# Deeper score look-ahead and a fourth probability buffer in the attention pipeline, with scaling placed ahead of the transposed-probability copies on the Scalar and Vector engines

A Trainium2 kernel in raw Bass, reviewed for correctness before it was run.

## The reference

~~~python
import functools
import jax, jax.numpy as jnp
from jax import lax
import numpy as np
D_MODEL = 1024
BATCH = 1
SEQ = 1024
DEPTH = 1
DEC_BATCH = 1
DEC_SEQ = 64
PAST_LEN = 512
CHUNK = 64
Q_BLOCK = 128
H_FOX = 8
HD_FOX = 64
D_FOX = H_FOX * HD_FOX
D_CONV = 512
CONV_WIDTH = 31
CONV_STATE = CONV_WIDTH - 1
H_MEM = 4
HD_MEM = 128
D_MEM = H_MEM * HD_MEM
N_MEM = 256
N_BRANCH = 3
PEER_HEADS = 8
PEER_NKEYS = 128
PEER_N = PEER_NKEYS * PEER_NKEYS
PEER_DK = 256
PEER_TOPK = 16
PEER_TOK_BLOCK = 128
EPS = 1e-6
OFF_Q = 0
OFF_K = OFF_Q + D_FOX
OFF_V = OFF_K + D_FOX
OFF_F = OFF_V + D_FOX
OFF_GLU = OFF_F + H_FOX
OFF_MQ = OFF_GLU + 2 * D_CONV
OFF_G = OFF_MQ + D_MEM
IN_COLS = OFF_G + N_BRANCH * D_MODEL
kernel_name = 'fox_conformer_memory_peer_stream_step'
def rmsnorm(x, w):
    xf = x.astype(jnp.float32)
    xf = xf * lax.rsqrt(jnp.mean(xf * xf, axis=-1, keepdims=True) + EPS)
    return (xf * w.astype(jnp.float32)).astype(x.dtype)
def layernorm(x, w, b):
    xf = x.astype(jnp.float32)
    mu = jnp.mean(xf, axis=-1, keepdims=True)
    xc = xf - mu
    var = jnp.mean(xc * xc, axis=-1, keepdims=True)
    out = xc * lax.rsqrt(var + EPS) * w.astype(jnp.float32) + b.astype(jnp.float32)
    return out.astype(x.dtype)
def project_in(x, norm_w, w_in, b_f):
    N, T = x.shape[:2]
    z = rmsnorm(x, norm_w) @ w_in
    q = z[..., OFF_Q:OFF_K].reshape(N, T, H_FOX, HD_FOX)
    k = z[..., OFF_K:OFF_V].reshape(N, T, H_FOX, HD_FOX)
    v = z[..., OFF_V:OFF_F].reshape(N, T, H_FOX, HD_FOX)
    logf = jax.nn.log_sigmoid((z[..., OFF_F:OFF_GLU] + b_f).astype(jnp.float32))
    glu = z[..., OFF_GLU:OFF_MQ]
    a = glu[..., :D_CONV] * jax.nn.sigmoid(glu[..., D_CONV:])
    mq = z[..., OFF_MQ:OFF_G].reshape(N, T, H_MEM, HD_MEM)
    gates = jax.nn.sigmoid(z[..., OFF_G:].reshape(N, T, N_BRANCH, D_MODEL))
    return q, k, v, logf, a, mq, gates
def fox_block(qb, k, v, q_term, k_term, q_pos, k_pos):
    s = jnp.einsum('nqhd,nkhd->nhqk', qb, k).astype(jnp.float32) * (HD_FOX ** -0.5)
    bias = jnp.swapaxes(q_term, 1, 2)[..., :, None] + jnp.swapaxes(k_term, 1, 2)[..., None, :]
    mask = k_pos[None, :] <= q_pos[:, None]
    s = jnp.where(mask, s + bias, -jnp.inf)
    p = jax.nn.softmax(s, axis=-1).astype(v.dtype)
    return jnp.einsum('nhqk,nkhd->nqhd', p, v)
def fox_prompt(q, k, v, logf):
    N, T = q.shape[:2]
    c = jnp.cumsum(logf, axis=1)
    nb = T // Q_BLOCK
    pos = jnp.arange(T)
    qb = jnp.swapaxes(q.reshape(N, nb, Q_BLOCK, H_FOX, HD_FOX), 0, 1)
    cb = jnp.swapaxes(c.reshape(N, nb, Q_BLOCK, H_FOX), 0, 1)
    pb = pos.reshape(nb, Q_BLOCK)
    out = lax.map(lambda blk: fox_block(blk[0], k, v, blk[1], -c, blk[2], pos), (qb, cb, pb))
    return jnp.swapaxes(out, 0, 1).reshape(N, T, H_FOX, HD_FOX)
def fox_sample(q, k, v, logf, ck, cv, clogf):
    P = ck.shape[1]
    S = q.shape[1]
    clogf = clogf.astype(jnp.float32)
    cnew = jnp.cumsum(logf, axis=1)
    suffix = lax.cumsum(clogf, axis=1, reverse=True) - clogf
    k_term = jnp.concatenate([suffix, -cnew], axis=1)
    keys = jnp.concatenate([ck.astype(k.dtype), k], axis=1)
    vals = jnp.concatenate([cv.astype(v.dtype), v], axis=1)
    return fox_block(q, keys, vals, cnew, k_term, P + jnp.arange(S), jnp.arange(P + S))
def conv_branch(a, hist, w_dw, b_dw, ln_w, ln_b, w_o):
    full = jnp.concatenate([hist.astype(a.dtype), a], axis=1)
    y = lax.conv_general_dilated(full, w_dw[:, None, :], window_strides=(1,), padding='VALID',
                                 dimension_numbers=('NWC', 'WIO', 'NWC'),
                                 feature_group_count=D_CONV) + b_dw
    y = jax.nn.silu(layernorm(y, ln_w, ln_b))
    return y @ w_o, full[:, -CONV_STATE:]
def mem_kv(mem, norm_w, w_kv, k_norm_w):
    N, M = mem.shape[:2]
    m = rmsnorm(mem, norm_w) @ w_kv
    mk = rmsnorm(m[..., :D_MEM].reshape(N, M, H_MEM, HD_MEM), k_norm_w)
    mv = m[..., D_MEM:].reshape(N, M, H_MEM, HD_MEM)
    return mk, mv
def mem_branch(mq, mk, mv, w_o):
    N, T = mq.shape[:2]
    s = jnp.einsum('nqhd,nkhd->nhqk', mq, mk.astype(mq.dtype)).astype(jnp.float32) * (HD_MEM ** -0.5)
    p = jax.nn.softmax(s, axis=-1).astype(mq.dtype)
    o = jnp.einsum('nhqk,nkhd->nqhd', p, mv.astype(mq.dtype))
    return o.reshape(N, T, D_MEM) @ w_o
def peer(h, w_q, keys1, keys2, u, v):
    N, T, D = h.shape
    n = N * T
    nb = -(-n // PEER_TOK_BLOCK)
    flat = jnp.pad(h.reshape(n, D), ((0, nb * PEER_TOK_BLOCK - n), (0, 0)))
    def block(xb):
        B = xb.shape[0]
        q = (xb @ w_q).reshape(B, PEER_HEADS, 2, PEER_DK // 2)
        s1 = jnp.einsum('bhd,hkd->bhk', q[:, :, 0], keys1).astype(jnp.float32)
        s2 = jnp.einsum('bhd,hkd->bhk', q[:, :, 1], keys2).astype(jnp.float32)
        v1, i1 = lax.top_k(s1, PEER_TOPK)
        v2, i2 = lax.top_k(s2, PEER_TOPK)
        cand = (v1[..., :, None] + v2[..., None, :]).reshape(B, PEER_HEADS, PEER_TOPK * PEER_TOPK)
        cidx = (i1[..., :, None] * PEER_NKEYS + i2[..., None, :]).reshape(B, PEER_HEADS, PEER_TOPK * PEER_TOPK)
        top, pos = lax.top_k(cand, PEER_TOPK)
        idx = jnp.take_along_axis(cidx, pos, axis=-1)
        g = jax.nn.softmax(top, axis=-1).astype(xb.dtype)
        ue = u[idx]
        ve = v[idx]
        act = jax.nn.gelu(jnp.einsum('bd,bhkd->bhk', xb, ue), approximate=False)
        return jnp.einsum('bhk,bhkd->bd', g * act, ve)
    out = lax.map(block, flat.reshape(nb, PEER_TOK_BLOCK, D))
    return out.reshape(nb * PEER_TOK_BLOCK, D)[:n].reshape(N, T, D)
def layer(x, conv_hist, mk, mv, fox_fn, w):
    N, T = x.shape[:2]
    q, k, v, logf, a, mq, gates = project_in(x, w['norm1'], w['w_in'], w['b_f'])
    q = rmsnorm(q, w['fox_qn'])
    k = rmsnorm(k, w['fox_kn'])
    o_fox = fox_fn(q, k, v, logf).reshape(N, T, D_FOX) @ w['w_fox_o']
    o_conv, conv_state = conv_branch(a, conv_hist, w['w_dw'], w['b_dw'], w['ln_w'], w['ln_b'], w['w_conv_o'])
    o_mem = mem_branch(rmsnorm(mq, w['mem_qn']), mk, mv, w['w_mem_o'])
    merged = gates[:, :, 0] * o_fox + gates[:, :, 1] * o_conv + gates[:, :, 2] * o_mem
    x = x + merged @ w['w_out']
    x = x + peer(rmsnorm(x, w['norm2']), w['pq'], w['pk1'], w['pk2'], w['pu'], w['pv'])
    return x, k, v, logf, conv_state
def setup_inputs(seed: int = 0) -> dict:
    key = jax.random.key(seed)
    ks = iter(jax.random.split(key, 40))
    def nrm(shape, scale):
        return jax.random.normal(next(ks), shape, jnp.float32) * scale
    def gain(shape):
        return 1.0 + nrm(shape, 0.05)
    L = DEPTH
    return {
        'x_prompt': nrm((BATCH, SEQ, D_MODEL), 1.0),
        'x_sample': nrm((DEC_BATCH, DEC_SEQ, D_MODEL), 1.0),
        'mem_prompt': nrm((BATCH, N_MEM, D_MODEL), 1.0),
        'cache_fox_k': nrm((L, DEC_BATCH, PAST_LEN, H_FOX, HD_FOX), 1.0),
        'cache_fox_v': nrm((L, DEC_BATCH, PAST_LEN, H_FOX, HD_FOX), 1.0),
        'cache_fox_logf': jax.nn.log_sigmoid(2.5 + nrm((L, DEC_BATCH, PAST_LEN, H_FOX), 0.5)),
        'cache_conv': nrm((L, DEC_BATCH, CONV_STATE, D_CONV), 0.5),
        'cache_mem_k': nrm((L, DEC_BATCH, N_MEM, H_MEM, HD_MEM), 1.0),
        'cache_mem_v': nrm((L, DEC_BATCH, N_MEM, H_MEM, HD_MEM), 1.0),
        'norm1_w': gain((L, D_MODEL)),
        'w_in': nrm((L, D_MODEL, IN_COLS), D_MODEL ** -0.5),
        'b_forget': 2.5 + nrm((L, H_FOX), 0.5),
        'fox_q_norm': gain((L, HD_FOX)),
        'fox_k_norm': gain((L, HD_FOX)),
        'w_fox_o': nrm((L, D_FOX, D_MODEL), D_FOX ** -0.5),
        'w_dw': nrm((L, CONV_WIDTH, D_CONV), CONV_WIDTH ** -0.5),
        'b_dw': nrm((L, D_CONV), 0.02),
        'conv_ln_w': gain((L, D_CONV)),
        'conv_ln_b': nrm((L, D_CONV), 0.02),
        'w_conv_o': nrm((L, D_CONV, D_MODEL), D_CONV ** -0.5),
        'mem_norm_w': gain((L, D_MODEL)),
        'w_mem_kv': nrm((L, D_MODEL, 2 * D_MEM), D_MODEL ** -0.5),
        'mem_q_norm': gain((L, HD_MEM)),
        'mem_k_norm': gain((L, HD_MEM)),
        'w_mem_o': nrm((L, D_MEM, D_MODEL), D_MEM ** -0.5),
        'w_out': nrm((L, D_MODEL, D_MODEL), D_MODEL ** -0.5),
        'norm2_w': gain((L, D_MODEL)),
        'peer_w_q': nrm((L, D_MODEL, PEER_HEADS * PEER_DK), D_MODEL ** -0.5),
        'peer_keys1': nrm((L, PEER_HEADS, PEER_NKEYS, PEER_DK // 2), (PEER_DK // 2) ** -0.5),
        'peer_keys2': nrm((L, PEER_HEADS, PEER_NKEYS, PEER_DK // 2), (PEER_DK // 2) ** -0.5),
        'peer_u': nrm((L, PEER_N, D_MODEL), D_MODEL ** -0.5),
        'peer_v': nrm((L, PEER_N, D_MODEL), 0.3),
    }
def reference(x_prompt, x_sample, mem_prompt, cache_fox_k, cache_fox_v, cache_fox_logf, cache_conv,
              cache_mem_k, cache_mem_v, norm1_w, w_in, b_forget, fox_q_norm, fox_k_norm, w_fox_o,
              w_dw, b_dw, conv_ln_w, conv_ln_b, w_conv_o, mem_norm_w, w_mem_kv, mem_q_norm, mem_k_norm,
              w_mem_o, w_out, norm2_w, peer_w_q, peer_keys1, peer_keys2, peer_u, peer_v):
    xp = x_prompt
    xs = x_sample
    pk, pv, pf, pc, pmk, pmv = [], [], [], [], [], []
    sk, sv, sf, sc = [], [], [], []
    for l in range(DEPTH):
        w = dict(norm1=norm1_w[l], w_in=w_in[l], b_f=b_forget[l], fox_qn=fox_q_norm[l], fox_kn=fox_k_norm[l],
                 w_fox_o=w_fox_o[l], w_dw=w_dw[l], b_dw=b_dw[l], ln_w=conv_ln_w[l], ln_b=conv_ln_b[l],
                 w_conv_o=w_conv_o[l], mem_qn=mem_q_norm[l], w_mem_o=w_mem_o[l], w_out=w_out[l],
                 norm2=norm2_w[l], pq=peer_w_q[l], pk1=peer_keys1[l], pk2=peer_keys2[l],
                 pu=peer_u[l], pv=peer_v[l])
        mk_p, mv_p = mem_kv(mem_prompt, mem_norm_w[l], w_mem_kv[l], mem_k_norm[l])
        hist0 = jnp.zeros((xp.shape[0], CONV_STATE, D_CONV), xp.dtype)
        xp, k_p, v_p, f_p, c_p = layer(xp, hist0, mk_p, mv_p, fox_prompt, w)
        pk.append(k_p); pv.append(v_p); pf.append(f_p); pc.append(c_p); pmk.append(mk_p); pmv.append(mv_p)
        fox_s = functools.partial(fox_sample, ck=cache_fox_k[l], cv=cache_fox_v[l], clogf=cache_fox_logf[l])
        xs, k_s, v_s, f_s, c_s = layer(xs, cache_conv[l], cache_mem_k[l], cache_mem_v[l], fox_s, w)
        sk.append(k_s); sv.append(v_s); sf.append(f_s); sc.append(c_s)
    return (xp, xs,
            jnp.stack(pk), jnp.stack(pv), jnp.stack(pf), jnp.stack(pc), jnp.stack(pmk), jnp.stack(pmv),
            jnp.stack(sk), jnp.stack(sv), jnp.stack(sf), jnp.stack(sc))
_drawn_inputs = setup_inputs
def setup_inputs(seed=0):
    import zlib
    import numpy as np
    out = dict(_drawn_inputs(seed))
    spreads = {}
    factors = {'cache_fox_logf': 21.532,
     'fox_q_norm': 4.113,
     'b_dw': 2.803,
     'conv_ln_b': 4.258,
     'mem_q_norm': 7.335}
    for name, (base, spread) in spreads.items():
        noise = np.random.default_rng([zlib.crc32(name.encode()), seed]).standard_normal(out[name].shape)
        drawn = base * np.exp(spread * noise) if base else spread * noise
        out[name] = __import__('jax').numpy.asarray(drawn.astype(out[name].dtype))
    for name, factor in factors.items():
        out[name] = (out[name] * factor).astype(out[name].dtype)
    return out
~~~

## The kernel before

This version passed the check below.

Parts that the change does not touch are left out, as marked.

~~~python
from contextlib import ExitStack
import concourse.bass as bass
from concourse import mybir
F32 = mybir.dt.float32
F32R = mybir.dt.float32r
U32 = mybir.dt.uint32
ALU = mybir.AluOpType
ACT = mybir.ActivationFunctionType
AX = mybir.AxisListType.X
P = 128
D = 1024
KC = D // P
SEQ = 1024
NT = SEQ // P
SAM = 64
SAMPLE = NT
PAST = 512
TOK = SEQ + P
HF, DF = 8, 64
HM, DM = 4, 128
NMEM = 256
DC = 512
CT = DC // P
CW = 31
HIST = CW - 1
NH, NK, TOPK = 8, 128, 16
EPS = 1e-6
MASKED = -1e30
LOWEST = -3.4e38
C_GLU = 3 * HF * DF + HF
C_MQ = C_GLU + 2 * DC
C_G = C_MQ + HM * DM
GATES = 3 * D
S0 = 1
BANK = 512
CONV_OUT = SEQ + HIST + SAM
# ... lines 37 to 50 left out
class Phase:
# ... lines 52 to 59 left out
    def sb(self, name, shape, dt=F32):
        return self.stack.enter_context(self.nc.sbuf_tensor(f"{self.tag}_{name}", shape, dt, side=self.side))
    def banks(self, name, n):
        return self.stack.enter_context(self.nc.psum_tensor(f"{self.tag}_{name}_ps", [P, n, BANK], F32))
    def sem(self, name, start=S0):
        sem = self.nc.alloc_semaphore(name=f"{self.tag}_{name}")
# ... lines 66 to 75 left out
class Lent:
# ... lines 77 to 82 left out
    def sb(self, name, shape, dt=F32):
        return self.stack.enter_context(self.nc.sbuf_tensor(name, shape, dt, side=self.side))
V_NORM1, V_MEMNORM, V_LNW, V_LNB, V_BDW, V_ROWS = 0, 8, 16, 20, 24, 28
TILE_ROWS = [P] * NT + [SAM]
SPANS = ((0, BANK), (BANK, BANK), (SEQ, SAM))
IN_CHUNKS = ("g0", "mk", "g1", "mv", "ga", "gb", "g2", "g3", "g4", "v", "g5", "q", "k", "mq")
NORMS = {"mk": DM, "q": DF, "k": DF, "mq": DM}
TURN_LAG = 2
Y_STORES = (("g3", 4), ("g4", 4), ("v", 5), ("g5", 6))
CACHED_RING = 3
# ... lines 93 to 116 left out
def front(nc, io, scr, c, head_qT, head_kT):
    groups = front_groups()
    NB, XS, MEMS = 4, NT + 1 + NMEM // P, NMEM // P
# ... lines 120 to 123 left out
    ROW_RING = 3
    with Phase(nc, "front") as p:
# ... lines 126 to 133 left out
        with nc.sbuf_tensor("front_mem_T_upper", [P, KC, NMEM], F32R) as mh, nc.sbuf_tensor("front_mem_T_lower", [P, KC, NMEM], F32R) as ml:
# ... lines 135 to 178 left out
        CACHED = PAST // P + MEMS
        mem_x = io["mem_prompt"][0].rearrange("(t p) d -> t p d", p=P)
        x_p = io["x_prompt"][0].rearrange("(t p) d -> t p d", p=P)
        by_rows = lambda name: io[name].rearrange("l b (t p) h d -> (l b t) p (h d)", p=P)
        sample_rows = lambda name: io[name][0, 0].rearrange("t h d -> t (h d)")
        mem_k, mem_v = by_rows("mem_k_prompt"), by_rows("mem_v_prompt")
        k_p, v_p = by_rows("fox_k_prompt"), by_rows("fox_v_prompt")
# ... lines 186 to 199 left out
        with nc.Block() as block:
            @block.sync
            def _(sp):
# ... lines 203 to 205 left out
                def load_w(ci):
                    name = IN_CHUNKS[ci]
                    if ci:
                        sp.wait_ge(s_wl, S0 + KC * ci)
                    src = (io["w_mem_kv"][0, :, (name == "mv") * BANK:((name == "mv") + 1) * BANK] if name in ("mk", "mv")
                           else io["w_in"][0, :, column[name]:column[name] + BANK])
                    for k in range(KC):
                        sp.dma_start(raw[:, k, :], src[k * P:(k + 1) * P, :]).then_inc(s_raw[k], 16)
                def load_cached(i):
                    if i < PAST // P:
                        src = io["cache_fox_k"][0, 0, i * P:(i + 1) * P].rearrange("t h d -> t (h d)")
                    else:
                        src = io["cache_mem_k"][0, 0, (i - PAST // P) * P:(i - PAST // P + 1) * P].rearrange("t h d -> t (h d)")
                    sp.dma_start(cached[:, i % CACHED_RING, :], src).then_inc(s_cache[i % CACHED_RING], 16)
                sp.dma_start(x[0][:], x_p[0]).then_inc(s_x[0], 16)
                sp.dma_start(rows[0:CW, 1, :], io["w_dw"][0]).then_inc(s_dw, 16)
                sp.dma_start(rows[0:HIST, 2, :], io["cache_conv"][0, 0]).then_inc(s_dw, 16)
                sp.dma_start(x[1][:], x_p[1]).then_inc(s_x[1], 16)
                load_w(0)
                for name, src in (("mk", "mem_k_norm"), ("q", "fox_q_norm"), ("k", "fox_k_norm"), ("mq", "mem_q_norm")):
                    sp.dma_start(gains[name][:], io[src][0].partition_broadcast(P)).then_inc(s_gain, 16)
                sp.dma_start(past[:], io["cache_fox_logf"][0, 0].rearrange("(t p) h -> p t h", p=P)).then_inc(s_past, 16)
                sp.dma_start(bias[:], io["b_forget"][0].rearrange("(h o) -> h o", o=1)).then_inc(s_bias, 16)
# ... lines 229 to 232 left out
                def store(g):
                    if g.kind in ("copy", "gate"):
                        b = g.by_act % ROW_RING
                        sp.wait_ge(s_kept, S0 + g.kept + 1)
                        if g.chunk == "mv":
                            dst = mem_v[g.at]
                        elif g.chunk == "v":
                            dst = v_s if g.at == SAMPLE else v_p[g.at]
                        else:
                            n = int(g.chunk[1])
                            dst = scr["gates"][g.at, 0:g.rows, n * BANK:(n + 1) * BANK]
                        sp.dma_start(dst, kept[0:g.rows, b, :]).then_inc(s_kout[b], 16)
                    elif g.chunk in ("k", "mk"):
                        sp.wait_ge(s_norm, S0 + g.norm + 1)
                        dst = mem_k[g.at] if g.chunk == "mk" else k_s if g.at == SAMPLE else k_p[g.at]
                        sp.dma_start(dst, rows[0:g.rows, g.norm % ROW_RING, :]).then_inc(s_nout[g.norm % ROW_RING], 16)
                def store_turned(ti, dst, n, halves):
                    sp.wait_ge(s_turnk, S0 + ti + 1)
                    if halves:
                        for k in range(2):
                            sp.dma_start(dst[k::2].rearrange("h d t -> d h t"), stage[k * DF:(k + 1) * DF, ti % 2, :, 0:n]).then_inc(s_tout[ti % 2], 16)
                    else:
                        for k in range(2):
                            sp.dma_start(dst[2 * k:2 * k + 2].rearrange("h d t -> d h t"), stage[:, ti % 2, 2 * k:2 * k + 2, 0:n]).then_inc(s_tout[ti % 2], 16)
                def store_norm_turned(g):
                    t0 = g.at * P
                    if g.chunk == "mk":
                        dst = scr["mkT"][0, :, :, t0:t0 + P]
                    elif g.chunk == "mq":
                        dst = scr["mqT"][:, :, t0:t0 + g.rows]
                    elif g.chunk == "q":
                        dst = scr["qT"][:, 0:DF, t0:t0 + g.rows]
                    else:
                        at = SEQ + PAST if g.at == SAMPLE else t0
                        dst = scr["kT"][:, 0:DF, at:at + g.rows]
                    store_turned(turn_index[g.i], dst, g.rows, g.chunk in ("q", "k"))
                def store_past():
                    sp.wait_ge(s_pkey, S0 + 1)
# ... lines 271 to 357 left out
            def _(pe):
# ... lines 359 to 413 left out
                def turn_cached(i):
                    ti, src = MEMS + i, cached[:, i % CACHED_RING, :]
                    pe.wait_ge(s_cache[i % CACHED_RING], S0 + 16 * (i // CACHED_RING + 1))
                    pe.wait_ge(s_turnk, S0 + ti - 1)
                    for h in range(CT):
                        ins = pe.transpose(pT[:, turned_of(ti), h * P:(h + 1) * P], src[:, h * P:(h + 1) * P], c.ident[:])
                    ins.then_inc(s_turn, 1)
                for xi in range(2):
# ... lines 422 to 461 left out
            def _(act):
# ... lines 463 to 469 left out
                def upper(xi):
# ... lines 471 to 473 left out
                    if xi + 2 < XS:
                        o = xi + 2
                        src = mem_x[o - NT - 1] if o > NT else x_p[o] if o < NT else io["x_sample"][0]
                        act.dma_start(x[o % 2][0:rows_of(o), :], src).then_inc(s_x[o % 2], 16)
                    for k in range(KC):
                        ins = act.activation(turned_x(xi, "upper")[:, k, :], pT[:, 2 * (xi % 2) + k // 4, k % 4 * P:k % 4 * P + n], ACT.Copy,
                                             scale=c.vec[:, v0 + k:v0 + k + 1])
                    ins.then_inc(s_xh, 1)
                    if xi + 2 < XS:
                        square(xi + 2)
                def take(g):
# ... lines 485 to 494 left out
                    elif g.kind in ("copy", "gate"):
# ... lines 496 to 498 left out
                        if r >= ROW_RING:
                            act.wait_ge(s_kout[r % ROW_RING], S0 + 16 * (r // ROW_RING))
                        act.activation(kept[0:g.rows, r % ROW_RING, :], pC[0:g.rows, bank, :], ACT.Sigmoid if g.kind == "gate" else ACT.Copy)\
                           .then_inc(s_kept, 1)
                    elif g.kind == "ga":
                        t0, n = SPANS[g.at]
                        at = 2 * HIST + SEQ if g.at == 2 else HIST + t0
                        act.activation(aT[:, g.j, at:at + n], pC[:, bank, 0:n], ACT.Copy).then_inc(s_kept, 1)
                    elif g.kind == "gb":
                        _, n = SPANS[g.at]
# ... lines 509 to 518 left out
                def keep_turned(ti, n):
                    act.wait_ge(s_turn, S0 + ti + 1)
                    if ti >= 2:
                        act.wait_ge(s_tout[ti % 2], S0 + 32 * (ti // 2))
                    act.activation(stage[:, ti % 2, :, 0:n], pT[:, turned_of(ti), :].rearrange("p (h t) -> p h t", t=P)[:, :, 0:n], ACT.Copy)\
                       .then_inc(s_turnk, 1)
                act.wait_ge(s_const, S0 + 1)
# ... lines 526 to 542 left out
            def _(dve):
# ... lines 544 to 562 left out
                def take(g):
                    if g.kind == "norm":
                        m, bank, head = g.norm, g.i % NB, NORMS[g.chunk]
                        H = BANK // head
                        heads = lambda ap: ap.rearrange("p (h d) -> p h d", d=head)
                        r = rows[0:g.rows, m % ROW_RING, :]
                        dve.wait_ge(s_sq, S0 + m + 1)
# ... lines 570 to 623 left out
                    dve.tensor_copy(logf[0:SAM, NT, :], pT[0:SAM, 3, NT * HF:(NT + 1) * HF]).then_inc(s_lrows, 1)
                def conv_ends():
                    dve.wait_ge(s_eturn, S0 + 1)
                    s.step(dve.tensor_copy(ends[:, 0, :], pT[0:HIST, 1, :]))
                    s.wait()
                    dve.tensor_copy(ends[:, 1, :], pT[0:HIST, 3, :]).then_inc(s_ends, 1)
                def conv():
                    t = Chain(dve, s_tap)
                    dve.wait_ge(s_a, S0 + len(SPANS) * CT)
                    dve.wait_ge(s_decout, S0 + 16 * 13)
                    for j in range(CT):
                        a, yj = aT[:, j, :], y[:, j % 2, :]
                        if j >= 2:
                            dve.wait_ge(s_yout[j % 2], S0 + 16 * (j // 2))
                        t.link(dve.tensor_scalar(yj, a[:, 0:CONV_OUT], taps[:, j, 0:1], c.vec[:, V_BDW + j:V_BDW + j + 1], ALU.mult, ALU.add))
                        for k in range(1, CW):
                            ins = dve.scalar_tensor_tensor(yj, a[:, k:k + CONV_OUT], taps[:, j, k:k + 1], yj, ALU.mult, ALU.add)
                            if k == CW - 1:
                                ins.then_inc(s_y, 1)
                            else:
                                t.link(ins)
                        if j == 0:
                            conv_ends()
                norm_x(0)
                norm_x(1)
                lower(0)
                lower(1)
                dve.wait_ge(s_cturn, S0 + 2)
                dve.tensor_copy(taps[:], pC[:, 2, 0:CT * CW].rearrange("p (j k) -> p j k", j=CT)).then_inc(s_const, 1)
                dve.tensor_copy(hist[:], pC[:, 3, 0:CT * HIST].rearrange("p (j k) -> p j k", j=CT)).then_inc(s_const, 1)
                for xi in range(2, XS):
                    lower(xi)
                dve.wait_ge(s_const, S0 + 4)
                dve.wait_ge(s_gain, S0 + 64)
                for name in ("q", "mq"):
                    s.step(dve.tensor_scalar(gains[name][:], gains[name][:], float(NORMS[name]) ** -0.5, None, ALU.mult))
                for g in groups[first["mk"]:first["g1"]]:
                    take(g)
                dve.wait_ge(s_group, S0 + last["mv"] + 1)
                s.step(dve.memset(aT[:, :, 0:HIST], 0.0))
                s.step(dve.tensor_copy(aT[:, :, HIST + SEQ:2 * HIST + SEQ], hist[:]))
                past_keys()
                dve.wait_ge(s_bias, S0 + 16)
                for g in groups[first["ga"]:first["gb"]]:
                    take(g)
                decay()
                for g in groups[first["gb"]:last["gb"] + 1]:
                    take(g)
                logf_rows()
                conv()
                s.wait()
                for g in groups[first["q"]:]:
                    take(g)
FOX_UNITS, MEM_UNITS = HF * (NT + 1), HM * (NT + 1)
UNITS = FOX_UNITS + MEM_UNITS
PROBS = 3
COLUMNS = 8
FOX_AHEAD, MEM_AHEAD = 2, 4
class Unit:
    def __init__(self, n):
        self.n, self.head, self.tile = n, n // (NT + 1), n % (NT + 1)
        self.fox = n < FOX_UNITS
        self.h = self.head if self.fox else self.head - HF
        self.b = self.head % 2
        self.rows = TILE_ROWS[self.tile]
        self.q_at = self.tile * P
        sample = self.tile == SAMPLE
        if self.fox:
            self.k_at, self.keys = (SEQ, PAST + SAM) if sample else (0, (self.tile + 1) * P)
            self.blocks = [(NT + j, P) for j in range(PAST // P)] + [(NT + PAST // P, SAM)] if sample else [(j, P) for j in range(self.tile + 1)]
        else:
            self.k_at, self.keys = NMEM * sample, NMEM
            self.blocks = [(NMEM // P * sample + j, P) for j in range(NMEM // P)]
        self.part = 2 if sample else self.tile // 4
        self.span = 3 * self.head + self.part
        self.col = 0 if sample else self.tile % 4 * P
        self.groups = [self.blocks[i:i + 4] for i in range(0, len(self.blocks), 4)]
        self.first, self.last = self.tile in (0, 4, SAMPLE), self.tile in (3, 7, SAMPLE)
class Span:
    def __init__(self, units):
        u = units[-1]
        self.n, self.fox, self.h, self.b, self.head, self.part = u.span, u.fox, u.h, u.b, u.head, u.part
        self.at, self.cols = units[0].q_at, sum(v.rows for v in units)
        self.blocks = [(vt, keys, units[j - 4 * self.part].col if self.fox and self.part < 2 and j > 4 * self.part else 0)
                       for j, (vt, keys) in enumerate(u.blocks)]
        self.groups = sum(len(v.groups) for v in units)
def attention_plan():
    units = [Unit(n) for n in range(UNITS)]
    step = -FOX_AHEAD
    for u in units:
        step = max(step, u.n - (FOX_AHEAD if u.fox else MEM_AHEAD))
        u.step, u.col_at = step, u.n % COLUMNS
        u.banks = [2 * (u.n % 2), 2 * (u.n % 2) + 1] if u.fox else [u.n % 4]
        u.slot, u.at = (u.n % PROBS, 0) if u.fox else (u.n // 2 % PROBS, u.n % 2 * BANK)
        before = units[:u.n]
        u.banks_after = max([o.n + 1 for o in before if set(o.banks) & set(u.banks)], default=0)
        u.probs_after = max([o.n + 1 for o in before if o.slot == u.slot and (o.fox or u.fox or o.at == u.at)], default=0)
    count = 0
    for u in units:
        u.group = [count + k for k in range(len(u.groups))]
        count += len(u.groups)
    spans = [Span([u for u in units if u.span == s]) for s in range(3 * (HF + HM))]
    for s in spans:
        s.until = max(u.group[-1] for u in units if u.span == s.n) + 1
    return units, spans
def blocks_at(n, spans):
    head, tile = n // (NT + 1), n % (NT + 1)
    now = []
    if 4 <= tile < SAMPLE and head < HF + HM:
        s = spans[3 * head]
        now.append((s, [b for b in range(len(s.blocks)) if b * 4 // len(s.blocks) == tile - 4]))
    for h, place in ((head, tile - SAMPLE), (head - 1, tile + 1)):
        if 0 <= h < HF + HM and 0 <= place < 4:
# ... lines 737 to 742 left out
class AttentionBuffers:
    def __init__(self, lent, first_head):
# ... lines 745 to 748 left out
        self.v = [sb(f"v{b}", [P, NT + PAST // P + 1, P]) for b in range(2)]
        self.probs = [sb(f"probs{k}", [P, 2 * BANK]) for k in range(PROBS)]
        self.pT = [sb(f"probs_T{k}", shape) for k, shape in enumerate(([P, NT // 2, BANK], [P, NT, BANK], [P, PAST // P + 1, SAM]))]
        self.top, self.total, self.inv = (sb(n, [P, COLUMNS]) for n in ("row_max", "row_sum", "row_scale"))
def attention(nc, io, scr, c, late):
    units, spans = attention_plan()
    n_past = PAST // P
    END = UNITS + 4
    with Phase(nc, "attn") as p:
# ... lines 758 to 760 left out
        S, T, O = p.banks("scores", 4), p.banks("turned", 2), p.banks("out", 2)
# ... lines 762 to 769 left out
        with nc.Block() as block:
# ... lines 771 to 812 left out
            def _(pool):
                pool.memset(v[0][:, :, DF:], 1.0).then_inc(s_ones, 1)
                pool.memset(v[1][:, :, 0:DF], 1.0).then_inc(s_ones, 1)
                for u in units[FOX_UNITS:]:
                    k = u.col_at
                    pool.wait_ge(s_inv, S0 + u.n + 1)
                    pool.tensor_scalar(rows_of(u), rows_of(u), inv[0:u.rows, k:k + 1], None, ALU.mult).then_inc(s_mscaled, 1)
            @block.tensor
            def _(pe):
                def scores(u):
                    K = DF + 2 if u.fox else DM
                    loads = lambda head: 16 * sum(2 if o < HF else 3 for o in range(head % 2, head + 1, 2))
                    if u.tile == 0:
                        pe.wait_ge(s_in[u.b], S0 + loads(u.head))
# ... lines 827 to 834 left out
                    if u.fox:
                        pe.wait_ge(s_scaled, S0 + u.n + 1)
                    else:
                        pe.wait_ge(s_mscaled, S0 + u.n - FOX_UNITS + 1)
                    for g, blocks in zip(u.group, u.groups):
                        pe.wait_ge(s_kept[g % 2], S0 + g // 2)
                        for k, (vt, keys) in enumerate(blocks):
                            at = (vt - u.blocks[0][0]) * P
                            ins = pe.transpose(T[0:keys, g % 2, k * P:k * P + u.rows], probs[u.slot][0:u.rows, u.at + at:u.at + at + keys],
                                               c.ident[0:u.rows, 0:u.rows])
                        ins.then_inc(s_turn, 1)
                def sums(s, some):
                    if 0 in some:
                        for e in range(2):
                            pe.wait_ge(s_kept[e], S0 + kept(s.until, e))
                        pe.wait_ge(s_o, S0 + max(0, s.n - 1))
                        if s.part == 0:
                            pe.wait_ge(s_v[s.b], S0 + 16 * sum(3 if o < HF else 2 for o in range(s.b, s.head + 1, 2)))
                    for i in some:
                        vt, keys, at = s.blocks[i]
                        ins = pe.matmul(O[:, s.n % 2, at:s.cols], v[s.b][0:keys, vt, :], pT[s.part][0:keys, i, at:s.cols],
                                        start=(i == 0), stop=(i == len(s.blocks) - 1), skip_group_check=True)
                        if i == len(s.blocks) - 1:
                            ins.then_inc(s_sums, 1)
                for n in range(-FOX_AHEAD, END):
                    if 0 <= n < UNITS:
                        turn(units[n])
                    for u in units:
                        if u.step == n:
                            scores(u)
                    for s, some in blocks_at(n, spans):
                        sums(s, some)
            def keep(eng, copy, u, e):
                for k, (g, blocks) in enumerate(zip(u.group, u.groups)):
                    if g % 2 == e:
                        keys = blocks[0][1]
                        eng.wait_ge(s_turn, S0 + g + 1)
                        eng.wait_ge(s_sums, S0 + max(0, u.span - 2))
                        copy(pT[u.part][0:keys, 4 * k:4 * k + len(blocks), u.col:u.col + u.rows],
                             T[0:keys, e, :].rearrange("p (k t) -> p k t", t=P)[:, 0:len(blocks), 0:u.rows]).then_inc(s_kept[e], 1)
            @block.scalar
            def _(act):
                def exps(u):
                    k = u.col_at
                    act.wait_ge(s_max, S0 + u.n + 1)
                    if u.probs_after:
                        act.wait_ge(s_turn, S0 + units[u.probs_after - 1].group[-1] + 1)
                    act.wait_ge(s_inv, S0 + max(0, u.n - COLUMNS + 1))
                    act.activation(rows_of(u), scores_of(u), ACT.Exp, bias=top[0:u.rows, k:k + 1],
                                   accum_out=total[0:u.rows, k:k + 1]).then_inc(s_exp, 1)
                def scaled(u):
                    k = u.col_at
                    act.wait_ge(s_inv, S0 + u.n + 1)
                    act.activation(rows_of(u), rows_of(u), ACT.Copy, scale=inv[0:u.rows, k:k + 1]).then_inc(s_scaled, 1)
                for n in range(-FOX_AHEAD, UNITS):
                    if n >= 0:
                        keep(act, lambda dst, src: act.activation(dst, src, ACT.Copy), units[n], 0)
                    for u in units[:FOX_UNITS]:
                        if u.step + 1 == n:
                            scaled(u)
                    for u in units:
                        if u.step == n:
                            exps(u)
            @block.vector
            def _(dve):
                def maxes(u):
                    k = u.col_at
                    dve.wait_ge(s_scores, S0 + u.n + 1)
                    dve.wait_ge(s_exp, S0 + max(0, u.n - COLUMNS + 1))
                    if u.fox:
                        own = scores_of(u)[:, u.keys - u.rows:u.keys]
                        dve.tensor_tensor(own, own, c.causal[0:u.rows, 0:u.rows], ALU.add).then_inc(s_masked, 1)
                        dve.wait_ge(s_masked, S0 + u.n + 1)
                    dve.tensor_reduce(top[0:u.rows, k:k + 1], scores_of(u), AX, ALU.max, negate=True).then_inc(s_max, 1)
                def row_scale(u):
                    k = u.col_at
                    dve.wait_ge(s_exp, S0 + u.n + 1)
                    o = u.n - COLUMNS
                    if o >= FOX_UNITS:
                        dve.wait_ge(s_mscaled, S0 + o - FOX_UNITS + 1)
                    elif o >= 0:
                        dve.wait_ge(s_scaled, S0 + o + 1)
                    dve.reciprocal(inv[0:u.rows, k:k + 1], total[0:u.rows, k:k + 1]).then_inc(s_inv, 1)
                def out(s):
                    dve.wait_ge(s_sums, S0 + s.n + 1)
                    if s.fox:
                        mine = slice(s.b * DF, (s.b + 1) * DF)
                        dve.tensor_copy(foxT[mine, s.h // 2, s.at:s.at + s.cols], O[mine, s.n % 2, 0:s.cols]).then_inc(s_o, 1)
                    else:
                        dve.tensor_copy(memT[:, s.h, s.at:s.at + s.cols], O[:, s.n % 2, 0:s.cols]).then_inc(s_o, 1)
                for n in range(-FOX_AHEAD, END):
                    if 0 <= n < UNITS:
                        keep(dve, lambda dst, src: dve.tensor_copy(dst, src), units[n], 1)
                    for u in units:
                        if u.step + 1 == n:
                            row_scale(u)
                    for u in units:
                        if u.step == n:
                            maxes(u)
                    for s, some in blocks_at(n, spans):
                        if len(s.blocks) - 1 in some:
                            out(s)
U_RING, V_RING = 8, 8
GROUP = 4
COLS = 32
DIAGS = 8
HEADS_AHEAD = 4
V_LAG, V_LAG_LAST = 12, 5
STEPS = NH * TOPK * NT + NH * TOPK // 2
HEADS = NH * (NT + 1)
ROUTE, SCORES_READ = 23, 6
def tile_of(n):
    return min(n // (NH * TOPK), SAMPLE)
def head_of(n):
    if n < NH * TOPK * NT:
        return n // TOPK, n % TOPK
    n -= NH * TOPK * NT
    return NH * NT + n // (TOPK // 2), n % (TOPK // 2)
def head_end(H):
    return TOPK * (H + 1) if H < NH * NT else NH * TOPK * NT + TOPK // 2 * (H - NH * NT + 1)
def tile_end(t):
    return head_end(NH * (t + 1) - 1)
class Weights:
    def __init__(self, phase, name, source):
        self.source, self.pieces = source, source.shape[0] // P
        self.buf = phase.sb(name, [P, self.pieces, source.shape[1]])
        self.ready = phase.sem(f"{name}_in_sbuf")
    def load(self, sp):
        for k in range(self.pieces):
            sp.dma_start(self.buf[:, k, :], self.source[k * P:(k + 1) * P, :]).then_inc(self.ready, 16)
    def wait(self, eng):
        eng.wait_ge(self.ready, S0 + 16 * self.pieces)
class Late:
    def __init__(self, nc, io, p, first_head):
        self.p = p
        sb = p.sb
        self.h2, self.h2T, self.x2 = sb("h2", [P, D]), sb("h2_T", [P, KC, P]), [sb("x2_0", [P, D])]
        self.keysT = sb("keys_T", [P, 2 * NH, NK])
        self.stats, self.mv, self.std, self.rstd = sb("ln_stats", [P, 6]), sb("ln_mean_var", [P, 2]), sb("ln_std", [P, 1]), sb("ln_scale", [P, 1])
        self.ss, self.root, self.inv = sb("x2_sum", [P, 1]), sb("x2_root", [P, 1]), sb("x2_scale", [P, 1])
        self.idx, self.g = sb("expert_idx", [P, HEADS_AHEAD, TOPK], U32), sb("expert_gate", [P, HEADS_AHEAD, TOPK])
        self.twins = sb("twin_identity", [P, SAM])
        self.twin_idx, self.twin_g = sb("twin_idx", [P, HEADS_AHEAD, TOPK // 2], U32), sb("twin_gate", [P, HEADS_AHEAD, TOPK // 2])
        self.dots, self.gl, self.wt = (sb(n, [P, COLS]) for n in ("dots", "gelu", "weights"))
        self.qs, self.qT = sb("q", [P, 2 * NK]), sb("q_T", [P, 2, P])
        self.top, self.topi, self.topf = sb("side_top", [P, 2, TOPK]), sb("side_idx", [P, 2, TOPK], U32), sb("side_idx_f", [P, 2, TOPK])
        self.hot = sb("one_hot", [P, 2 * TOPK * TOPK])
        self.best, self.pos = sb("best", [P, TOPK]), sb("best_pos", [P, TOPK], U32)
        self.split, self.splitf = sb("pos_split", [P, 2, TOPK], U32), sb("pos_split_f", [P, 2, TOPK])
        self.pick, self.iota = sb("picked", [P, 2 * TOPK]), sb("iota", [P, TOPK])
        self.ebias, self.ex, self.esum, self.einv = sb("exp_bias", [P, 1]), sb("exps", [P, TOPK]), sb("exp_sum", [P, 1]), sb("exp_scale", [P, 1])
        with Lent(nc, None) as lent:
# ... lines 987 to 1007 left out
def merge_and_experts(nc, io, scr, c, L, p):
# ... lines 1009 to 1020 left out
    BK, HALVES, GATE_AT = DC // P, 6 * (NT + 1), (0, 2, 1)
# ... lines 1022 to 1040 left out
    with nc.Block() as block:
        @block.sync
        def _(sp):
# ... lines 1044 to 1057 left out
            load_y(0)
            for s, (name, dst) in enumerate((("peer_keys1", h2), ("peer_keys2", x2[0]))):
                sp.dma_start(dst[:].rearrange("p (h d) -> p h d", h=NH), io[name][0].rearrange("h k d -> k h d")).then_inc(s_keys, 16)
            load_gates(0)
            load_gates(1)
# ... lines 1063 to 1129 left out
        def _(pe):
            for h in range(NH):
                if h == 0:
                    pe.wait_ge(s_keys, S0 + 32)
                if h >= 2:
                    pe.wait_ge(s_kkeep, S0 + h - 1)
                for s, src in enumerate((h2, x2[0])):
                    ins = pe.transpose(pH[:, h % 2, s * P:(s + 1) * P], src[:, h * P:(h + 1) * P], c.ident[:])
                ins.then_inc(s_kturn, 1)
            def turn_y(t):
# ... lines 1140 to 1164 left out
            def turn_merged(t):
# ... lines 1166 to 1170 left out
                pe.wait_ge(s_hT, S0 + t)
                src = h2 if t else m[0]
                for k in range(KC):
                    ins = pe.transpose(pH[:, k // 4, (k % 4) * P:(k % 4 + 1) * P], src[:, k * P:(k + 1) * P], c.ident[:])
                ins.then_inc(s_mturn, 1)
            def project_out(t, i):
# ... lines 1177 to 1302 left out
        def _(act):
            for h in range(NH):
                act.wait_ge(s_kturn, S0 + h + 1)
                act.activation(keysT[:, 2 * h:2 * h + 2, :], pH[:, h % 2, 0:2 * P].rearrange("p (s k) -> p s k", s=2), ACT.Copy)\
                   .then_inc(s_kkeep, 1)
            act.wait_ge(s_twins, S0 + 1)
# ... lines 1309 to 1321 left out
            def keep_merged(t):
                act.wait_ge(s_mturn, S0 + t + 1)
                act.activation((mT if t else L.mT0)[:], pH[:].rearrange("p a (k t) -> p (a k) t", t=P), ACT.Copy).then_inc(s_mT, 1)
            def square(t):
                act.wait_ge(s_x2, S0 + t + 1)
# ... lines 1327 to 1330 left out
            def keep_h2(t):
                act.wait_ge(s_hturn, S0 + t + 1)
                act.wait_ge(s_q, S0 + NH * t)
                act.activation(h2T[:], pH[:].rearrange("p a (k t) -> p (a k) t", t=P), ACT.Copy).then_inc(s_hT, 1)
            def keep_query(R):
                act.wait_ge(s_q, S0 + R + 1)
                act.wait_ge(s_qt, S0 + R)
                act.activation(qs[:], pQ[:, 0, 0:2 * NK], ACT.Copy).then_inc(s_qk, 1)
            def keep_turned(R):
                act.wait_ge(s_qt, S0 + R + 1)
                act.wait_ge(s_sc, S0 + R)
                act.activation(qT[:], pQ[:, 0, 2 * P:4 * P].rearrange("p (s t) -> p s t", s=2), ACT.Copy).then_inc(s_qtk, 1)
            def exps(R):
                act.wait_ge(s_eb, S0 + R + 1)
                act.wait_ge(s_gate, S0 + R)
                act.activation(ex[:], best[:], ACT.Exp, bias=ebias[:, 0:1], accum_out=esum[:]).then_inc(s_ex, 1)
            def diagonals(G):
                act.wait_ge(s_wt, S0 + G + 1)
                for n in range(GROUP * G, GROUP * (G + 1)):
                    if n >= DIAGS:
                        act.wait_ge(s_sum, S0 + n - DIAGS + 1)
                    rows = SAM if tile_of(n) == SAMPLE else P
                    act.activation(diag[n % DIAGS][:, 0:rows], twins[:] if rows == SAM else c.ident[:], ACT.Copy,
                                   scale=wt[:, n % COLS:n % COLS + 1]).then_inc(s_diag, 1)
            def gelu(G):
# ... lines 1356 to 1358 left out
            def keep_sum(t):
                act.wait_ge(s_sum, S0 + tile_end(t))
                act.wait_ge(s_y, S0 + t)
                act.activation(tile_sum[:], acc[:].rearrange("p a n -> p (a n)"), ACT.Copy).then_inc(s_tile, 1)
            root_y(0)
            for t in range(NT + 1):
# ... lines 1365 to 1424 left out
        def _(dve):
# ... lines 1426 to 1428 left out
            sides = [pS[:, 0, i * NK:(i + 1) * NK] for i in range(2)]
            pairs = lambda ap: ap.rearrange("p (m a) -> p m a", a=TOPK)
            def route(R, piece):
                a = R % HEADS_AHEAD
# ... lines 1433 to 1488 left out
                elif piece == 15:
# ... lines 1490 to 1494 left out
                    if R >= NH * NT:
                        dve.wait_ge(s_done, S0 + R + 1)
                        halves(twin_idx[:, a, :], idx[:, a, :], s_tidx)
            def halves(dst, src, done):
                half = TOPK // 2
                dve.tensor_copy(dst[0:SAM], src[0:SAM, 0:half]).then_inc(done, 1)
                dve.tensor_copy(dst[SAM:P], src[SAM:P, half:]).then_inc(done, 1)
            def gate(R):
                a = R % HEADS_AHEAD
# ... lines 1504 to 1566 left out
            def gated(t, br):
# ... lines 1568 to 1574 left out
                for h in range(2):
                    cols = slice(h * BANK, (h + 1) * BANK)
                    gate_of, dst = gates[r % 2][0:n, cols], m[t % 2][0:n, cols]
                    dve.wait_ge(s_prod, S0 + 2 * r + h + 1)
                    dve.tensor_tensor(gate_of if br else dst, pP[0:n, h, :], gate_of, ALU.mult).then_inc(s_used, 1)
                    dve.wait_ge(s_used, S0 + 2 * r + h + 1)
                    if br:
                        sums.link(dve.tensor_tensor(dst, dst, gate_of, ALU.add))
                    behind(2 * r + h)
                dve.sem_inc(s_gused[r % 2], 1)
# ... lines 1585 to 1628 left out
OUTS = (("y_prompt", (1, SEQ, D)), ("y_sample", (1, SAM, D)),
# ... lines 1630 to 1636 left out
def build(nc, io):
    scr = {name: nc.dram_tensor(f"scr_{name}", shape, F32).ap() for name, shape in (
# ... lines 1639 to 1641 left out
    with ExitStack() as stack:
        c = Constants()
        c.ident = stack.enter_context(nc.sbuf_tensor("identity", [P, P], F32))
        c.vec = stack.enter_context(nc.sbuf_tensor("feature_vectors", [P, V_ROWS], F32))
        c.causal = stack.enter_context(nc.sbuf_tensor("causal_mask", [P, P], F32))
        c.eps = stack.enter_context(nc.sbuf_tensor("eps", [P, 1], F32))
# ... lines 1648 to 1654 left out
INS = ("x_prompt", "x_sample", "mem_prompt", "cache_fox_k", "cache_fox_v", "cache_fox_logf", "cache_conv",
# ... lines 1656 to 1658 left out
def kernel(**inputs):
# ... lines 1660 to 1665 left out
    for name in INS:
        a = _np.ascontiguousarray(inputs[name])
        arrays[f"in_{name}"] = a
        io[name] = nc.dram_tensor(f"in_{name}", a.shape, _mybir.dt.from_np(a.dtype), kind="ExternalInput").ap()
    for name, shape in OUTS:
        io[name] = nc.dram_tensor(f"out_{name}", shape, F32, kind="ExternalOutput").ap()
# ... lines 1672 to 1675 left out
~~~

## The change

The attention phase runs as a software pipeline over 108 (head, tile) units. The change computes scores three units ahead instead of two for the fox heads and adds a fourth probability buffer to hold the extra unit. It also places the row scaling before the PSUM copies on ScalarE and VectorE, so that the tensor engine finds the next unit's probabilities normalised earlier. The results are meant to be unchanged, with fewer stalls.

~~~diff
--- before.py
+++ after.py
@@ -675,11 +675,11 @@
                 for g in groups[first["q"]:]:
                     take(g)
 FOX_UNITS, MEM_UNITS = HF * (NT + 1), HM * (NT + 1)
 UNITS = FOX_UNITS + MEM_UNITS
-PROBS = 3
+PROBS = 4
 COLUMNS = 8
-FOX_AHEAD, MEM_AHEAD = 2, 4
+FOX_AHEAD, MEM_AHEAD = 3, 4
 class Unit:
     def __init__(self, n):
         self.n, self.head, self.tile = n, n // (NT + 1), n % (NT + 1)
         self.fox = n < FOX_UNITS
@@ -886,13 +886,13 @@
                     k = u.col_at
                     act.wait_ge(s_inv, S0 + u.n + 1)
                     act.activation(rows_of(u), rows_of(u), ACT.Copy, scale=inv[0:u.rows, k:k + 1]).then_inc(s_scaled, 1)
                 for n in range(-FOX_AHEAD, UNITS):
-                    if n >= 0:
-                        keep(act, lambda dst, src: act.activation(dst, src, ACT.Copy), units[n], 0)
                     for u in units[:FOX_UNITS]:
                         if u.step + 1 == n:
                             scaled(u)
+                    if n >= 0:
+                        keep(act, lambda dst, src: act.activation(dst, src, ACT.Copy), units[n], 0)
                     for u in units:
                         if u.step == n:
                             exps(u)
             @block.vector
@@ -922,13 +922,13 @@
                         dve.tensor_copy(foxT[mine, s.h // 2, s.at:s.at + s.cols], O[mine, s.n % 2, 0:s.cols]).then_inc(s_o, 1)
                     else:
                         dve.tensor_copy(memT[:, s.h, s.at:s.at + s.cols], O[:, s.n % 2, 0:s.cols]).then_inc(s_o, 1)
                 for n in range(-FOX_AHEAD, END):
-                    if 0 <= n < UNITS:
-                        keep(dve, lambda dst, src: dve.tensor_copy(dst, src), units[n], 1)
                     for u in units:
                         if u.step + 1 == n:
                             row_scale(u)
+                    if 0 <= n < UNITS:
+                        keep(dve, lambda dst, src: dve.tensor_copy(dst, src), units[n], 1)
                     for u in units:
                         if u.step == n:
                             maxes(u)
                     for s, some in blocks_at(n, spans):
~~~

## The check

The check is the build for the chip, then a run in the instruction-level simulator with its race detector on. The run must end, and the outputs must be finite and agree with the reference within bounds. The ways it can end:

A. it passes
B. a data race: two accesses to the same memory (SBUF, PSUM or DRAM) that nothing orders, a PSUM bank conflict among them
C. a semaphore race: a wait that different increments can meet, or an increment or clear that is not ordered with a wait and can change what the wait sees
D. deadlock or hang: instructions wait on each other for ever, whether the build finds the cycle, the simulator stops, or the run times out
E. NaN or inf turns up in an output or on the way
F. wrong values: finite, but they differ from the reference by more than the check allows
G. a read of memory that was never written or still holds another tile's data, or an access out of bounds
H. the build refuses the kernel: no space, an operand or instruction that the hardware rules do not allow, or a check of the builder such as low-precision accumulation
I. the chip stops the program with an error

## The review, before the run

**Least trusted: `blocks_at` at negative steps.** Both the PE and DVE loops run `for n in range(-FOX_AHEAD, END)` and call `blocks_at(n, spans)` without a guard. Its first branch is `if 4 <= tile < SAMPLE and head < HF + HM: s = spans[3 * head]`, which sets no lower bound on `head`. There are 36 spans, so `head = -1` selects `spans[-3]`. That is `spans[33]`: memory head 11, part 0, two blocks.

The selected blocks satisfy `b * 4 // len(s.blocks) == tile - 4`. With two blocks, `b=0` gives 0 and `b=1` gives 2.
- n = -1: tile 8, so the branch is not taken.
- n = -2: tile 7 needs 3, so the list is empty. The old look-ahead started here and was harmless.
- n = -3: tile 6 needs 2, so block 1 is selected. This step is new.

At step -3 the PE issues `scores(0)` and then `sums(spans[33], [1])`. Since 0 is not in `some`, all waits in `sums` are skipped, including `s_v`. The matmul reads `v[1][0:128, 1, :]` and `pT[0][0:128, 1, 0:512]` and writes `O[:, 1, 0:512]` with `start=False`. It also increments `s_sums`, because block 1 is the last block.

What orders those reads?
- `v[1]` is written by `pool.memset(v[1][:, :, 0:DF], 1.0)` and by the DMA loads of head 1's values. The stray matmul is preceded only by the `s_in[0]` wait visible in `scores`, which covers head 0's query and key loads. The `s_v[1]` wait is missing, so read and load are unordered.
- `pT[0]` has not yet been filled by any `keep`. Its bytes are either never written (NaN) or left from the front phase.

DVE takes the same list. `if len(s.blocks) - 1 in some: out(s)` runs `out(spans[33])` after `maxes(0)` and waits for `s_sums >= S0 + 34`. The stray matmul provides one increment. `row_scale(0)` at step -2 is never reached, so ACT's `scaled(0)` and PE's `turn(0)` also stop.

So there is an unordered `v[1]` access, an unfilled `pT[0]` read and a certain hang. The matmul needs nothing from the stuck DVE, and the `v[1]` load should not depend on this sum. The race should therefore be reportable before every engine has gone idle. If the detector stays silent, the unfilled `pT[0]` read or the deadlock would be the failure.

**Other places checked**
- Score banks: fox unit n reuses unit n-2's pair. `banks_after` is n-1, and `exps(n-2)` belongs to step n-5, before `scores(n)` at n-3. The wait using it is not shown but is unchanged.
- Probability slots: fox unit n reuses n-4's slot. `exps(n)` at step n-3 waits for n-4's last transpose, issued at PE step n-4. Safe.
- Fox-to-memory seam: units 71 and 72 share step 68. Unit 72 takes slot 0 after unit 68's transpose, which PE issues first in that step. Units 74, 76 and 78 wait on 69, 70 and 71. Safe.
- Reordering: `scaled(n+2)` needs `row_scale(n+2)`, now first in DVE step n. That needs `exps(n+2)` from ACT step n-1 and, from the ninth unit on, the scaling of the unit eight back, which ACT issues earlier still. No new cycle.
- Transposed banks: at most two groups per unit. Group g waits for g-2, never a group later in its own unit. Safe.
- `top`, `total` and `inv` columns: eight columns with waits eight units back; look-ahead is at most four. Safe.
- Space: one more `[P, 2 * BANK]` fp32 buffer adds 4 KiB per partition. The full allocation is not visible, so a small risk remains.
- Numerics: the arithmetic is unchanged apart from the stray matmul.

Chances: A 2%, B 43%, C 1%, D 32%, E 7%, F 1%, G 9%, H 4%, I 1%.

Forecast: B.

## The result

The version failed with a data race.

~~~text
RaceCondition: Single-core race (core 0)
READ(attn_v1) without proper synchronization with prior op WRITE(attn_v1) which is Pool instruction #237, but this READ is only synchronized with Pool instructions through #235.
Prior Instruction I-6162 :  PL Memset out=[dt.float32@attn_v1_set:[[1664, 128], [128, 13], [1, 64]]] mode=Const constant=1065353216  update:S[attn_ones]++1
Current Instruction I-6240 :  PE Matmult out=[dt.float32@attn_out_ps_set+512:[[1024, 128], [1, 512]]] in=[dt.float32@attn_probs_T0_set+512:[[2048, 128], [1, 512]], dt.float32@attn_v1_set+128:[[1664, 128], [1, 128]]] start_tensor_calc=False stop_tensor_calc=True tile_size=(128, 128) tile_position=(0, 0)  update:S[attn_summed]++1
~~~

## The repair

A later version passed the same check. Against the failing version:

~~~diff
--- before.py
+++ after.py
@@ -723,19 +723,19 @@
         u.group = [count + k for k in range(len(u.groups))]
         count += len(u.groups)
     spans = [Span([u for u in units if u.span == s]) for s in range(3 * (HF + HM))]
     for s in spans:
         s.until = max(u.group[-1] for u in units if u.span == s.n) + 1
     return units, spans
 def blocks_at(n, spans):
     head, tile = n // (NT + 1), n % (NT + 1)
     now = []
-    if 4 <= tile < SAMPLE and head < HF + HM:
+    if 4 <= tile < SAMPLE and 0 <= head < HF + HM:
         s = spans[3 * head]
         now.append((s, [b for b in range(len(s.blocks)) if b * 4 // len(s.blocks) == tile - 4]))
     for h, place in ((head, tile - SAMPLE), (head - 1, tile + 1)):
         if 0 <= h < HF + HM and 0 <= place < 4:
             s = spans[3 * h + 1]
             now.append((s, [b for b in range(len(s.blocks)) if b * 4 // len(s.blocks) == place]))
     if tile == 3 and head:
         s = spans[3 * head - 1]
         now.append((s, list(range(len(s.blocks)))))
~~~

## Why

**The fault.** `blocks_at` takes any step number and begins with `head, tile = n // (NT + 1), n % (NT + 1)`. Its first branch, `if 4 <= tile < SAMPLE and head < HF + HM:`, has no lower bound on `head`. The PE and DVE loops both start at `-FOX_AHEAD` and call `blocks_at(n, spans)` unguarded, so the look-ahead constant decides which negative steps reach it.

With NT + 1 = 9, the negative steps are:
- n = -1: head -1, tile 8. The branch needs tile < 8, so nothing is selected.
- n = -2: head -1, tile 7. The branch is taken and `spans[3 * head]` is `spans[-3]`. Python wraps this to `spans[33]` of 36: memory head 11, part 0, two blocks. The filter `b * 4 // len(s.blocks) == tile - 4` wants 3, but the values are 0 and 2. The list is empty and nothing is issued.
- n = -3: head -1, tile 6. The filter wants 2, and block 1 matches.

The old `FOX_AHEAD` of 2 started at the harmless empty list. The new value of 3 adds the step that selects a block.

At n = -3 the PE issues `scores(0)` and then `sums(spans[33], [1])`. Every wait in `sums` stands under `if 0 in some:`, which is false here, so the `s_kept`, `s_o` and `s_v` waits are all skipped.

The resulting matmul matches the message operand by operand:
- `attn_v1_set+128` is `v[1]` at block 1 (128 columns per block, s.b = 11 % 2 = 1).
- `attn_probs_T0_set+512` is `pT[0]` at block 1.
- `attn_out_ps_set+512` is `O` bank 33 % 2 = 1, with 512 columns.
- `start_tensor_calc=False stop_tensor_calc=True` is the last block of two.

The prior write is `pool.memset(v[1][:, :, 0:DF], 1.0)`, which covers columns 0 to 63 of that block. The PE is ordered only behind Pool instruction #235, and the memset is #237. The genuine sums of that span have the same operands for block 1, but there the PE issues block 0 first, behind the `s_v` wait.

**What would have followed (not run).** In DVE order at n = -3, `out(spans[33])` stands before `row_scale(0)` of step -2. It waits for `s_sums` to reach S0 + 34. The PE has supplied one increment. Its next sums come after `turn(0)`, which waits for `s_scaled`, hence for ACT's `scaled(0)`, hence for `s_inv` from that `row_scale(0)`. This is a cycle, and the detector stopped the run before it showed.

**The repair.** The one changed line is `if 4 <= tile < SAMPLE and 0 <= head < HF + HM:`. At n = -3 the list is now empty. Both the PE's stray matmul and the DVE's stray `out` disappear, and with them the race, the read of `pT[0]` before any `keep`, and the false wait. This cures the cause: the instruction should never have been issued. No wait was added to quiet the report.

The rest of the change was kept in a version that passes: `PROBS = 4`, `FOX_AHEAD = 3` and the two reorderings. `FOX_AHEAD` exposed the fault but passes the check with the bound. The fourth buffer and the reorderings have no part in it.

**Not settled.** What Pool instruction #235 is, and what `pT[0]` held at that moment, cannot be read from what is printed. The last branch, `if tile == 3 and head:`, also accepts a negative head, but only from n = -6, which this look-ahead never reaches.

## On a chip

Probably a hang: the DVE's wait for `s_sums` at S0 + 34 cannot be met, and the Trainium skill's "Debugging Trainium Hangs" lists an unsatisfiable set of semaphore waits as a cause (not run on a chip). The raced values alone might leave no trace, since by the code the next sums into bank 1 of `O` begin with `start=(i == 0)` and overwrite them; the extra increment of `s_sums` would remain, and it puts every later count of that semaphore one too high.

## The review in hindsight

The review was right in letter and cause. The deciding step was to evaluate `blocks_at` at each negative step with real numbers. It noted that "`head = -1` selects `spans[-3]`", then applied the block filter to find n = -2 empty and n = -3 selecting block 1. That separates the old look-ahead, which had the same missing bound, from the new one.

The second decisive step was to see that "Since 0 is not in `some`, all waits in `sums` are skipped". The review predicted the matmul's operands as they appear in the message: `v[1]` block 1, `pT[0]` block 1, bank 1 of `O`, `start=False`.

It also put the race before the hang by asking what the matmul itself had to wait for, and found nothing that depended on the stuck DVE.

One looseness: it named both the Pool memset and the value load as writers of `v[1]`, but drew its conclusion from the load alone: "so read and load are unordered". The tool reported the memset. That write is the easier one to establish, since the memset line is printed and the load is not. The hang it called certain follows from the printed code, but no run shows it.

## What to carry to other kernels

When a software pipeline's look-ahead grows, evaluate every step-indexed helper at each new prologue step, not only at the steady state. In Python, floor division and modulo turn a negative step into a plausible tile, and a negative index silently picks an item from the end of the list. Look also at waits placed under a "first block" condition: an entry that starts at a later block skips all of them.
